# A change to a kernel

A Trainium2 kernel in raw Bass. Each change is traced through the code before it is run; then its result is given, and at the end why.

## The inputs

From the reference program:

~~~python
D_MODEL = 1024
BATCH = 1
SEQ = 1024
DEPTH = 1
GRID_W = 64
CTX_LEN = 256
A_HEADS = 4
A_DQK = 128
A_DV = 256
A_QK_WIDTH = A_HEADS * A_DQK
A_WIDTH = A_HEADS * A_DV
MLSTM_CHUNK = 128
SHORT_CONV_W = 5
B_GROUPS = 4
B_WIDTH = 1024
B_CHUNK = 128
ROWS_PER_CHUNK = B_CHUNK // GRID_W
D_FF = -(-(8 * D_MODEL) // (3 * 256)) * 256
N_MOD = 6
EPS = 1e-6
IN_SIZES = (A_QK_WIDTH, A_QK_WIDTH, A_WIDTH, A_WIDTH, 4 * A_HEADS, B_WIDTH, B_WIDTH, D_MODEL, D_MODEL)
IN_WIDTH = sum(IN_SIZES)
IN_SPLITS = tuple(int(s) for s in np.cumsum(IN_SIZES)[:-1])
kernel_name = 'hybrid_mlstm_gmlp_diffusion_block'
_drawn_inputs = setup_inputs
def setup_inputs(seed: int = 0) -> dict:
    key = jax.random.key(seed)
    ks = jax.random.split(key, 24)
    L, D = DEPTH, D_MODEL
    def nrm(k, shape, scale):
        return jax.random.normal(k, shape, jnp.float32) * scale
    gate_i = nrm(ks[11], (L, 2, A_HEADS), 0.1)
    gate_f = jnp.linspace(3.0, 6.0, A_HEADS, dtype=jnp.float32) + nrm(ks[12], (L, 2, A_HEADS), 0.1)
    gate_b = jnp.stack([gate_i, gate_f], axis=2).reshape(L, 4 * A_HEADS)
    return {
        'x': nrm(ks[0], (BATCH, SEQ, D), 1.0),
        'c': nrm(ks[1], (BATCH, D), 1.0),
        'ctx': nrm(ks[2], (BATCH, CTX_LEN, D), 1.0),
        'c_ctx': nrm(ks[3], (D,), 1.0),
        'w_ada': nrm(ks[4], (L, D, N_MOD * D), 0.5 * D ** -0.5),
        'b_ada': nrm(ks[5], (L, N_MOD * D), 0.02),
        'norm1_g': 1.0 + nrm(ks[6], (L, D), 0.1),
        'norm2_g': 1.0 + nrm(ks[7], (L, D), 0.1),
        'w_in': nrm(ks[8], (L, D, IN_WIDTH), D ** -0.5),
        'conv_w': nrm(ks[9], (L, SHORT_CONV_W, 2 * A_QK_WIDTH), SHORT_CONV_W ** -0.5),
        'conv_b': nrm(ks[10], (L, 2 * A_QK_WIDTH), 0.02),
        'gate_b': gate_b,
        'head_g': 1.0 + nrm(ks[13], (L, A_HEADS, A_DV), 0.1),
        'vnorm_g': 1.0 + nrm(ks[14], (L, B_WIDTH), 0.1),
        'w_spatial': nrm(ks[15], (L, B_GROUPS, B_CHUNK, B_CHUNK), 0.5 * B_CHUNK ** -0.5),
        'b_spatial': 1.0 + nrm(ks[16], (L, B_GROUPS, B_CHUNK), 0.1),
        'w_pa': nrm(ks[17], (L, A_WIDTH, D), A_WIDTH ** -0.5),
        'w_pb': nrm(ks[18], (L, B_WIDTH, D), B_WIDTH ** -0.5),
        'w_out': nrm(ks[19], (L, D, D), D ** -0.5),
        'w_ff1': nrm(ks[20], (L, D, D_FF), D ** -0.5),
        'w_ff3': nrm(ks[21], (L, D, D_FF), D ** -0.5),
        'w_ff2': nrm(ks[22], (L, D_FF, D), D_FF ** -0.5),
        'final_g': 1.0 + nrm(ks[23], (D,), 0.1),
    }
def setup_inputs(seed=0):
    import zlib
    import numpy as np
    out = dict(_drawn_inputs(seed))
    spreads = {}
    factors = {'ctx': 6.6,
     'c_ctx': 3.809,
     'b_ada': 2.676,
     'norm1_g': 3.007,
     'conv_b': 64.0,
     'head_g': 5.695,
     'vnorm_g': 8.0,
     'b_spatial': 4.552,
     'norm2_g': 4.788}
    for name, (base, spread) in spreads.items():
        noise = np.random.default_rng([zlib.crc32(name.encode()), seed]).standard_normal(out[name].shape)
        drawn = base * np.exp(spread * noise) if base else spread * noise
        out[name] = __import__('jax').numpy.asarray(drawn.astype(out[name].dtype))
    for name, factor in factors.items():
        out[name] = (out[name] * factor).astype(out[name].dtype)
    return out
~~~

## The kernel

This version passes the check below. Parts that the changes do not touch are left out, as marked.

~~~python
from contextlib import ExitStack
import concourse.bass as bass
from concourse import mybir
F32 = mybir.dt.float32
F32R = mybir.dt.float32r
I32 = mybir.dt.int32
ALU = mybir.AluOpType
ACT = mybir.ActivationFunctionType
AX = mybir.AxisListType.X
ds = bass.ds
P = 128
D = 1024
KT = D // P
NLAT, NCTX = 1024, 256
LT, CT = NLAT // P, NCTX // P
TT = LT + CT
HALF = 512
HEADS, DQK, DV = 4, 128, 256
L = 128
DFF = 2816
CW = 256
# ... lines 22 to 27 left out
CQ, CK, CV, CO, CG, CU, CVB, CGA, CGB = 0, 512, 1024, 2048, 3072, 3088, 4112, 5136, 6160
NEG = -1.0e30
DVA = DV + 2
QSCALE = 0.25 * DQK ** -0.5
N_H, N_V, N_U, N_O = 0, 12, 16, 18
# ... lines 33 to 40 stand in the diff
OPENS = (True, True, True, False, False, False, True)
CLOSES = (False, True, False, False, True, True, True)
# ... lines 43 to 62 left out
KH = KT // 2
GATES, GB = 8, 16
RAW_F = 16 * GB + 32
FILL = (GATES - 1, GATES + 3)
# ... lines 67 to 86 left out
    def enter(self, i, per, before=0):
# ... lines 88 to 91 left out
def build(nc, x, c, ctx, c_ctx, w_ada, b_ada, norm1_g, norm2_g, w_in, conv_w, conv_b, gate_b, head_g,
# ... lines 93 to 96 left out
    ada_v, win_v = rows_first(w_ada), rows_first(w_in)
    pa_v, pb_v, wo_v = rows_first(w_pa), rows_first(w_pb), rows_first(w_out)
    f1_v, f3_v, f2_v = rows_first(w_ff1), rows_first(w_ff3), rows_first(w_ff2)
    ya_dram = nc.dram_tensor("ya_dram", [P, KT, NLAT], F32, kind="Internal").ap()
    yb_dram = nc.dram_tensor("yb_dram", [P, KT, NLAT], F32, kind="Internal").ap()
    g_dram = nc.dram_tensor("g_dram", [P, 2 * KT, NLAT], F32, kind="Internal").ap()
# ... lines 103 to 108 stand in the diff
    w_dram = nc.dram_tensor("w_dram", [P, DU, PRODUCTS, 2, HALF], F32, kind="Internal").ap()
    es = ExitStack()
    with es:
        def sb(name, shape, dt=F32, stack=es):
            return stack.enter_context(nc.sbuf_tensor(name, shape, dt))
# ... lines 114 to 132 left out
        with ExitStack() as sM:
            with ExitStack() as tmp:
                ada_raw = [[sb(f"ada_raw{h}_{k}", [P, 2, HALF], stack=tmp) for k in range(KH)] for h in range(2)]
            R_hi = sb("R_hi", [P, KT, NLAT], F32R, sM)
# ... lines 137 to 139 left out
            R_lo = sb("R_lo", [P, KT, NLAT], F32R, sM)
# ... lines 141 to 150 left out
            whi2 = sb("whi2", [P, 2, 8 * CW], F32R, sM)
# ... lines 152 to 154 left out
            wlo2 = sb("wlo2", [P, 2, 8 * CW], F32R, sM)
            with ExitStack() as sH:
                ctx_hi = sb("ctx_hi", [P, KT, NCTX], F32R, sH)
                ctx_lo = sb("ctx_lo", [P, KT, NCTX], F32R, sH)
# ... lines 159 to 164 left out
                with ExitStack() as s1:
                    mask = sb("mask", [P, 2, L], stack=s1)
                    G5 = sb("G5", [P, 5, 8, TT], stack=s1)
                    nMB = sb("nMB", [P, 2, NLAT], stack=s1)
                    hc = sb("hc", [P, 5, 2, TT], stack=s1)
                    cwh = sb("cwh", [P, 2, 6], stack=s1)
                    hgh = sb("hgh", [P, 2], stack=s1)
# ... lines 172 to 179 stand in the diff
                    with ExitStack() as tmp:
                        gate_out32 = sb("gate_out32", [P, GN], stack=tmp)
                    Cst = sb("Cst", [P, 2, 2, DVA], stack=s1)
# ... lines 183 to 198 left out
            with ExitStack() as sU:
                with ExitStack() as s3:
                    V = sb("V", [P, LT, D], stack=s3)
# ... lines 202 to 240 left out
        with ExitStack() as sF:
# ... lines 242 to 291 left out
                T_hi.append(sb(f"T_hi{n}", [P, KH, HALF], F32R, sF))
                T_lo.append(sb(f"T_lo{n}", [P, KH, HALF], F32R, sF))
# ... lines 294 to 299 stand in the diff
        def xs_at(t):
            return xs[:, (t + LT // 2) % LT, :]
# ... lines 302 to 310 left out
        M_FILL = (((0, 1), 0, 0), ((2, 3), 0, 0), ((4,), 0, 1), ((5,), 0, 1), ((6,), 0, 1), ((4,), 1, 4), ((5,), 1, 4),
# ... lines 312 to 342 left out
            return h32[:, k % 3 * TT * P:(k % 3 + 1) * TT * P]
        def h_ctx(k):
# ... lines 345 to 350 stand in the diff
        def update_bank(j, d):
            bank = d if j == 1 else 2 + d
            return PM[:, bank * HALF:bank * HALF + DVA - 1]
# ... lines 354 to 358 left out
        consts = sem("consts")
# ... lines 360 to 363 left out
        ada_late = [sem(f"ada_late{n}") for n in range(2)]
# ... lines 365 to 368 left out
        tile_done = sem("tile_done")
        slot_free = [sem(f"slot_free{s}") for s in range(2)]
# ... lines 371 to 382 left out
        adarow_ready = sem("adarow_ready")
        adacol_done = sem("adacol_done")
# ... lines 385 to 387 left out
        h_lo = sem("h_lo")
# ... lines 389 to 397 left out
        gcol_done = sem("gcol_done")
# ... lines 399 to 417 left out
        h_written = sem("h_written")
# ... lines 419 to 492 left out
        out_done = sem("out_done")
        eps_at, eps_half_at = rs[:, 3, 14:15], rs[:, 3, 15:16]
# ... lines 495 to 500 stand in the diff
        def _(sp):
            def load_modulation(half, k, landed):
# ... lines 503 to 510 left out
            def load(n, *sources):
                for half in range(2):
                    for view, col, width in sources:
                        sp.lower_ap_dma(view[:, 4 * half:4 * half + 4, ds(col, width)])
                    sp.wait_ge(w_ready[half], n + 1)
                    at = 0
                    for view, col, width in sources:
                        dst = raw[half][:, :].rearrange("p (k n) -> p k n", k=4)[:, :, at:at + width]
                        sp.dma_start(dst, view[:, 4 * half:4 * half + 4, ds(col, width)])\
                            .then_inc(raw_in[half], 16)
                        at += width
            def load_half(half, *sources):
                sp.wait_ge(w_ready[half], 1)
                at = 0
                for view, col, width in sources:
                    dst = raw[half][:, :].rearrange("p (k n) -> p k n", k=4)[:, :, at:at + width]
# ... lines 527 to 557 left out
            def load_rows(n, block_no):
                for half in range(2):
                    sp.lower_ap_dma(f2_v[:, ds(block_no * 2 + half, 1), :])
                    sp.wait_ge(w_ready[half], n + 1)
# ... lines 562 to 572 stand in the diff
                sp.dma_start(ya_dram[:, ds(h * 2, 2), :], sgo[:, :, :]).then_inc(spill, 16)
            sp.wait_ge(vecT, 1)
            sp.wait_ge(rows_ready, 1)
            load_half(0, (win_v, CQ, DQK), (win_v, CK, DQK))
# ... lines 577 to 589 stand in the diff
            spill_ya(HEADS - 1)
            load(N_V + 3, (win_v, CVB + 3 * CW, CW))
# ... lines 592 to 603 left out
            sp.wait_ge(spill, 16 * HEADS + 1)
# ... lines 605 to 727 left out
        def _(pool):
# ... lines 729 to 755 left out
            pool.wait_ge(h_lo, 2 * KT)
# ... lines 757 to 760 left out
            nc.gpsimd.memset(zer[:, :], 0.0).then_inc(consts, 1)
            nc.gpsimd.memset(ones[:, :], 1.0).then_inc(consts, 1)
            nc.gpsimd.memset(mpv[:, :], 0.0).then_inc(consts, 1)
            pool.wait_ge(gates_mm, len(GATE_MOVES))
            own.link(nc.gpsimd.memset(mask[:, :, :], 0.0))
            for d, sign in ((0, 1), (1, -1)):
                nc.gpsimd.affine_select(out=mask[:, d, :], in_=mask[:, d, :], compare_op=ALU.is_ge, fill=NEG,
                                        base=0, pattern=[[sign, L]], channel_multiplier=-sign)\
                    .then_inc(consts, 1)
            for pad in (slice(0, PAD), slice(PAD + NLAT, 2 * PAD + NLAT)):
# ... lines 771 to 777 stand in the diff
                pool.dma_start(m_dram[:, at].rearrange("o (h n) -> (o h) n", h=HEADS), rows).then_inc(gate_in, 16)
# ... lines 779 to 783 left out
            def weigh(h):
# ... lines 785 to 791 left out
                for d in range(2):
# ... lines 793 to 798 stand in the diff
                pool.wait_ge(nm_ready, h * 2 + 2)
                load_maxima(h + 1)
            weigh(HEADS - 1)
            pool.wait_ge(spill, 16 * HEADS + 1)
# ... lines 803 to 811 left out
            pool.wait_ge(tile_done, T_U)
# ... lines 813 to 930 left out
        def _(act):
            own = Chain(act, act_own)
            def split_hi(raw_at, buf, free=None, scaled=None, halves=(0, 1)):
                if free is not None:
                    act.wait_ge(tile_done, free)
                for half in halves:
                    if scaled is None:
                        act.wait_ge(raw_in[half], raw_at)
                    else:
                        act.wait_ge(w2_scaled, scaled + half)
                    nc.scalar.activation(whi[buf][:, half * 4 * CW:(half + 1) * 4 * CW], raw[half][:, :],
                                         ACT.Copy).then_inc(hi_done, 1)
# ... lines 943 to 973 left out
            for k in range(KT):
                if k == 3:
                    split_hi(32, A, halves=(1,))
                if k == KH:
                    act.wait_ge(ada_mm, KT)
                    nc.scalar.activation(mod_row_buf[1], mod_row_bank, ACT.Copy).then_inc(adarow_ready, 1)
# ... lines 980 to 982 left out
                if k % 2 == 1:
                    if k >= 3:
                        act.wait_ge(h_lo, 2 * (k - 3) + 1)
# ... lines 986 to 988 left out
                nc.scalar.activation(ctx_hi[:, k, :], xnT[:, k, 0:NCTX], ACT.Identity, scale=a1[:, 1, k:k + 1],
# ... lines 990 to 996 stand in the diff
            def kc_out(T):
# ... lines 998 to 1009 stand in the diff
                act.wait_ge(conv_done, h * 3 + (which + 1))
                nc.scalar.activation(dst, src, ACT.Tanh, scale=0.5).then_inc(th_done, 1)
            def weights_b(h):
                act.wait_ge(small_in, h * 32 + 32)
                act.wait_ge(qk_ready, h * 2 + 2)
                for d in range(2):
                    for t in range(LT):
                        at = slice(t * L, (t + 1) * L)
                        i = nc.scalar.activation(WB[:, d, at], nMB[:, d, at], ACT.Exp,
                                                 bias=hc[:, 3, d, CT + t:CT + t + 1])
                i.then_inc(wb_ready, 1)
            def weights_d(h):
                act.wait_ge(nm_ready, h * 2 + 2)
                for d in range(2):
                    for t in range(LT):
                        at = PAD + t * L
                        i = nc.scalar.activation(work[:, d, at:at + L], work[:, d, at:at + L], ACT.Exp,
                                                 bias=hc[:, 0, d, CT + t:CT + t + 1])
# ... lines 1028 to 1037 stand in the diff
                for n, t in enumerate((4, 3, 5, 2, 6, 1, 7, 0)):
                    act.wait_ge(h_written, h * 16 + (10 + n // 2 * 2))
# ... lines 1040 to 1045 left out
            nc.scalar.activation(frow[0:4, :], PM[64:68, GC:GC + TT * P], ACT.Copy).then_inc(f_copied, 1)
            nc.scalar.activation(frow[32:36, 0:NCTX], PM[96:100, GC + NCTX - 1:GC - 1:-1], ACT.Copy)\
# ... lines 1048 to 1102 stand in the diff
            for i in range(2):
                for t in range(LT):
                    if i == 0 and t == 2:
                        act.wait_ge(spill, 16 * HEADS + 1)
                    if t in (2, 5):
                        split_next(2 * i + t // 3 + (N_V + 2), 2 * (1 - i) + t // 3, T_V + LT if i else None)
                    act.wait_ge(tile_done, i * LT + (T_V + t + 1))
                    nc.scalar.activation(V[:, t, i * HALF:(i + 1) * HALF], held[0][t % 4], ACT.Gelu_apprx_tanh)\
                        .then_inc(slot_free[t % 4 // 2], 1)
                    if i == 1:
                        act.wait_ge(slot_free[t % 4 // 2], T_V // 2 + LT // 2 + t // 4 * 2 + t % 2 + 2)
# ... lines 1114 to 1116 left out
            for q in range(0, 4, 2):
                nc.scalar.activation(Tr_hi[:, q:q + 2, :], Tacc[:, q:q + 2, :], ACT.Copy).then_inc(sums_hi_d, 1)
            act.wait_ge(wspT_done, 1)
            nc.scalar.activation(wspT[:, :, :], PM[:, HALF:2 * HALF].rearrange("p (g t) -> p g t", g=4),
                                 ACT.Copy).then_inc(sums_hi_d, 1)
# ... lines 1122 to 1392 left out
        def _(dve):
# ... lines 1394 to 1406 left out
            def split_lo(n, buf, halves=(0, 1)):
                for half in halves:
                    at = slice(half * 4 * CW, (half + 1) * 4 * CW)
                    dve.wait_ge(hi_done, n * 2 + (half + 1))
                    v.tensor_tensor(wlo[buf][:, at], raw[half][:, :], whi[buf][:, at].bitcast(F32),
                                    ALU.subtract).then_inc(w_ready[half], 1)
            def split_lo_piece(n, buf, piece):
                half, at = piece // 4, slice(piece * CW, (piece + 1) * CW)
                dve.wait_ge(hi_done, n * 2 + (half + 1))
                i = v.tensor_tensor(wlo[buf][:, at], raw[half][:, piece % 4 * CW:(piece % 4 + 1) * CW],
                                    whi[buf][:, at].bitcast(F32), ALU.subtract)
                if piece % 4 == 3:
                    i.then_inc(w_ready[half], 1)
            def split_lo_half(n, buf, half):
                at = slice(half * 4 * CW, (half + 1) * 4 * CW)
                dve.wait_ge(hi_done, n * 2 + (half + 1))
                v.tensor_tensor(wlo[buf][:, at], raw[half][:, :], whi[buf][:, at].bitcast(F32), ALU.subtract)\
                    .then_inc(w_ready[half], 1)
# ... lines 1425 to 1484 left out
            for k in range(KT):
# ... lines 1486 to 1488 left out
                if k >= 3:
                    dve.wait_ge(h_lo, 2 * k - 4)
# ... lines 1491 to 1501 left out
                v.tensor_tensor(R_lo[:, k, :], h_lat(k), R_hi[:, k, :].bitcast(F32), ALU.subtract).then_inc(h_lo, 1)
                dve.wait_ge(h_ready, k + k // 2 + 2 if k % 2 == 0 else k + k // 2 + 2)
                dve.wait_ge(h_hi, 2 * k + 2)
                v.tensor_tensor(ctx_lo[:, k, :], h_ctx(k), ctx_hi[:, k, :].bitcast(F32), ALU.subtract)\
# ... lines 1506 to 1512 stand in the diff
                v.tensor_copy(cwh[:, 0, :].unsqueeze(2), taps[:, :, ds(h, 1)])
                own.link(v.tensor_copy(cwh[:, 1, :].unsqueeze(2), taps[:, :, ds(h + HEADS, 1)]))
            def conv(dst, src, which, width):
                own.link(v.tensor_scalar(dst, src[:, 0:width], cwh[:, which, 1:2], cwh[:, which, 0:1],
                                         ALU.mult, ALU.add))
                for m in range(1, TAPS):
                    i = v.scalar_tensor_tensor(out=dst, in0=src[:, m:m + width],
                                               scalar=cwh[:, which, m + 1:m + 2], in1=dst,
                                               op0=ALU.mult, op1=ALU.add)
                    if m < TAPS - 1:
# ... lines 1523 to 1529 stand in the diff
            dve.wait_ge(gate_in, 16 * 5)
            v.tensor_scalar(urow[0:4, :], PM[0:4, GC:GC + TT * P], gb[0:4, 0:1], None, ALU.add)
            v.tensor_scalar(urow[32:36, 0:NCTX], PM[32:36, GC + NCTX - 1:GC - 1:-1], gb[32:36, 0:1], None, ALU.add)
            own.link(v.tensor_scalar(urow[32:36, NCTX:], PM[32:36, GC + TT * P - 1:GC + NCTX - 1:-1],
                                     gb[32:36, 0:1], None, ALU.add))
            dve.wait_ge(f_copied, 3)
# ... lines 1536 to 1544 stand in the diff
            dve.wait_ge(consts, 7)
            for j in range(TT):
                at = slice(j * L, (j + 1) * L)
# ... lines 1548 to 1574 left out
            def tile_gates():
                dve.wait_ge(gcol_done, 1)
# ... lines 1577 to 1589 left out
                dve.wait_ge(consts, 14)
            def columns_of(h):
                v.tensor_copy(hc[:, :, :, :],
# ... lines 1593 to 1601 stand in the diff
                own.link(v.scalar_tensor_tensor(out=qT[:, :], in0=WB[:, 0, :], scalar=1.0, in1=qT[:, :],
# ... lines 1603 to 1609 left out
            def attend(h):
# ... lines 1611 to 1626 left out
                for j in range(TT):
                    for d in range(2):
                        if j == TT - 1:
                            continue
                        bank = update_bank(j, d)
                        dve.wait_ge(dc_done, h * 18 + (2 * j + d + 1))
                        if j == 0:
                            v.tensor_copy(Cst[:, d, 1, 0:DVA - 1], bank).then_inc(c_ready, 1)
                        else:
                            dve.wait_ge(c_ready, h * 18 + (2 * j + d - 1))
                            t = tile_of(d, j)
                            v.scalar_tensor_tensor(out=Cst[:, d, (j + 1) % 2, 0:DVA - 1],
                                                   in0=Cst[:, d, j % 2, 0:DVA - 1], scalar=hc[:, 4, d, t:t + 1],
                                                   in1=bank, op0=ALU.mult, op1=ALU.add).then_inc(c_ready, 1)
# ... lines 1641 to 1647 stand in the diff
                    dve.wait_ge(num_done, h * 16 + (2 * (j - CT) + 2))
# ... lines 1649 to 1652 left out
                    for d, t in ((0, t0), (1, t1)):
                        bank = PM[:, d * HALF:d * HALF + DV] if j % 2 else PD[d][:, 0:DV]
                        if j - CT < LT // 2:
                            v.tensor_scalar(Hh[:, t - CT, :], bank, den[:, 2, d:d + 1], None, ALU.mult)\
                                .then_inc(h_written, 1)
                        else:
# ... lines 1659 to 1682 stand in the diff
                columns_of(h)
                taps_of(h)
                dve.wait_ge(head_cols, h + 1)
# ... lines 1686 to 1692 stand in the diff
            for q in range(4):
# ... lines 1694 to 1705 left out
            dve.wait_ge(act_own, TT - 1 + HEADS * LT + LT)
# ... lines 1707 to 2084 left out
        def _(pe):
            mm = nc.tensor.matmul
            def ready(n, half):
                pe.wait_ge(w_ready[half], n + 2)
# ... lines 2089 to 2092 left out
            def channels(s, n, buf, m, hi, lo, dst=None, done=tile_done, ks=range(KT)):
                w = [q[buf][:, :].rearrange("p (k n) -> p k n", k=KT)[:, :, m * P:(m + 1) * P]
                     for q in (whi, wlo)]
                width = NCTX if hi is ctx_hi else HALF
                dst = PD[s] if dst is None else dst
                for k in ks:
                    if k % 4 == 0:
                        ready(n, k // 4)
                    for step, (wk, src) in enumerate(((w[0], hi), (w[0], lo), (w[1], hi))):
                        for e, part in enumerate(halves(src, k)):
                            i = mm(dst[:, e * HALF:e * HALF + width], wk[:, k, :], part,
                                   start=(k == 0 and step == 0), stop=(k == KT - 1 and step == 2))
                if ks[-1] == KT - 1:
                    i.then_inc(done, 1)
            def tokens(s, n, buf, hi, lo, tiles, wait=None):
                w = [q[buf][:, :].rearrange("p (k n) -> p k n", k=KT) for q in (whi, wlo)]
                for e, t in enumerate(tiles):
                    at = slice(t * P, (t + 1) * P)
                    for k in range(KT):
                        if k % 4 == 0:
                            ready(n, k // 4)
                        if wait is not None:
                            wait(k)
                        for step, (src, wk) in enumerate(((hi, w[0]), (hi, w[1]), (lo, w[0]))):
                            i = mm(PD[s][:, e * HALF:e * HALF + CW], src[:, k, at], wk[:, k, :],
                                   start=(k == 0 and step == 0), stop=(k == KT - 1 and step == 2))
                i.then_inc(tile_done, 1)
# ... lines 2120 to 2211 left out
            def gate_columns():
                pe.wait_ge(row_ready, 1)
                for t in range(TT):
                    mm(PM[:, 16 * t:16 * t + 16], gstk[:, t * P:(t + 1) * P], gsel[:, :], start=True, stop=True)
                mm(PM[:, 160:320], ones[:, :], dg[:, :, :, :].rearrange("p k r j -> p (k r j)"),
                   start=True, stop=True).then_inc(gcol_done, 1)
            def v_tile(i, t):
                pe.wait_ge(slot_free[t % 4 // 2], T_V // 2 + max(4 * i + t // 4 * 2 + t % 2, 1))
                w = [q[:, :, :].rearrange("p b (k n) -> p k b n", k=KT) for q in ((whi2, wlo2), (wo_hi2, wo_lo2))[i]]
                dst = held[0][t % 4].rearrange("p (b n) -> p b n", b=2)
                for k in range(KT):
# ... lines 2223 to 2225 left out
                    for step, (src, wk) in enumerate(((R_hi, w[0]), (R_hi, w[1]), (R_lo, w[0]))):
                        last = mm(dst, src[:, k, t * P:(t + 1) * P], wk[:, k, :, :],
                                  start=(k == 0 and step == 0), stop=(k == KT - 1 and step == 2))
                last.then_inc(tile_done, 1)
            def v_part(t, b, ks=range(KT)):
                if b == 0 and ks[0] == 0:
                    pe.wait_ge(slot_free[t // 2], T_V // 2 + 1)
                w = [q[:, b, :].rearrange("p (k n) -> p k n", k=KT) for q in (whi2, wlo2)]
                for k in ks:
                    if k % 4 == 0:
                        ready(N_V + b, k // 4)
                    for step, (src, wk) in enumerate(((R_hi, w[0]), (R_hi, w[1]), (R_lo, w[0]))):
                        last = mm(held[0][t][:, b * CW:(b + 1) * CW], src[:, k, t * P:(t + 1) * P], wk[:, k, :],
# ... lines 2239 to 2284 stand in the diff
                            continue
                        t = tile_of(d, j)
# ... lines 2287 to 2293 left out
                           start=True, stop=True).then_inc(dc_done, 1)
                    if j < CT:
# ... lines 2296 to 2302 stand in the diff
                    def past(d, bank, lat):
                        pe.wait_ge(c_ready, h * 18 + (2 * j + d - 1))
# ... lines 2305 to 2315 left out
                    else:
                        for d in range(2):
# ... lines 2318 to 2327 stand in the diff
                        for t in range(2):
                            v_part(t, 0, ks)
# ... lines 2330 to 2332 left out
                for m in range(2):
                    for t in range(LT):
# ... lines 2335 to 2340 stand in the diff
            head(HEADS - 1, last=True)
            def free(T):
                pe.wait_ge(slot_free[T % 2], T // 2 + 1)
# ... lines 2344 to 2349 left out
            pe.wait_ge(pm_free, 2 * HEADS + 2)
            pe.wait_ge(small_in, 32 * HEADS + 32)
# ... lines 2352 to 2354 left out
            def mod_sums():
                pe.wait_ge(sums_ready, 2)
                for q in range(4):
                    for n, part in enumerate((Tr_hi, Tr_lo)):
                        for e in range(2):
                            last = mm(PM[0:4, (2 + e) * HALF:(3 + e) * HALF], pick_r[:, q, :],
# ... lines 2361 to 2579 left out
~~~

## The check

Each version is built for the chip and then run in the instruction-level simulator with its race detector on. The run must end, and the outputs must be finite and agree with the reference within bounds. A version can fail by a data race, a semaphore race, a deadlock, NaN or inf, wrong values, a read of memory that it has not written, or a refusal by the build. The simulator fills memory that was never written with NaN and refuses most reads of bytes that still belong to an earlier tile. The race detector takes semaphore waits and drains, with what follows from them, as order. Queue order serves between TensorE's matmuls and transposes, except in the row-tile case below; on another engine it does not order a compute instruction's write after an earlier compute instruction's read, whatever the distance. It also counts as data races, when nothing orders them, two engines on one PSUM bank and 32-partition quadrant, reads included; two matmuls from different row tiles of one tiling mode into one bank and quadrant; and two Pool instructions in which different Q7 cores both read or both write the same 16 partitions, the cores being counted from each operand's start partition. A wait on an engine's compute instruction covers its earlier compute instructions. Most reads of SBUF or PSUM bytes last written under another tensor's name are refused, padding included.

## Change 1, to the kernel above

~~~diff
--- before.py
+++ after.py
@@ -33,8 +33,10 @@
 T_H, T_V, T_U, T_P1 = 0, 40, 56, 64
 GN = (NLAT + NCTX) // 4
 GATE_MOVES = (((0, 0, 256), (1, 0, 320), (3, 0, 320)), ((0, 256, 320), (2, 128, 320)), ((2, 0, 128),))
-HT = 10
-A, B = 0, 1
+HT = 5
+VT = 2 * (LT + CT)
+A, B, VA, VB = 0, 1, 4, 5
+V_BANK = (2, 3, 0, 1) * 4 + (2, 3, 2, 3)
 LINKS_H = 50
 MAGIC = float(0x5F3759DF)
 BANK_OF = (0, 2, 1, 0, 1, 0, 3)
@@ -103,6 +105,7 @@
     xs_dram = nc.dram_tensor("xs_dram", [P, LT, D], F32, kind="Internal").ap()
     mod_dram = nc.dram_tensor("mod_dram", [4, D], F32, kind="Internal").ap()
     yT_dram = nc.dram_tensor("yT_dram", [P, 2, 4, KH, HALF], F32, kind="Internal").ap()
+    v_dram = nc.dram_tensor("v_dram", [P, HEADS, TT * DVA], F32, kind="Internal").ap()
     m_dram = nc.dram_tensor("m_dram", [1, 2 * HEADS * NLAT], F32, kind="Internal").ap()
     f_dram = nc.dram_tensor("f_dram", [P, NBLK, NLAT], F32, kind="Internal").ap()
     fs_dram = nc.dram_tensor("fs_dram", [P, DU, 4, 2, HALF], F32, kind="Internal").ap()
@@ -172,8 +175,11 @@
                     den = sb("den", [P, 4, 2], stack=s1)
                     work = sb("work", [P, 2, NLAT + 2 * PAD], stack=s1)
                     kcraw = sb("kcraw", [P, NCTX + 2 * PAD], stack=s1)
+                    kT = sb("kT", [P, TT * P], stack=s1)
+                    with ExitStack() as tmp:
+                        vw_hi = sb("vw_hi", [P, 2, 8 * CW], F32R, tmp)
+                        vw_lo = sb("vw_lo", [P, 2, 8 * CW], F32R, tmp)
                     qT = sb("qT", [P, NLAT], stack=s1)
-                    kT = sb("kT", [P, TT * P], stack=s1)
                     WB = sb("WB", [P, 2, NLAT], stack=s1)
                     ktok = sb("ktok", [P, TT, DQK], stack=s1)
                     vaug = sb("vaug", [P, TT, DVA], stack=s1)
@@ -294,6 +300,10 @@
             g2B = sb("g2B", [P, D], stack=sF)
         whi = [q[:, b, :] for q in (whi2, wo_hi2) for b in range(2)]
         wlo = [q[:, b, :] for q in (wlo2, wo_lo2) for b in range(2)]
+        whi += [vw_hi[:, b, :] for b in range(2)]
+        wlo += [vw_lo[:, b, :] for b in range(2)]
+        v_stage = [nMB[:, :, :].rearrange("p d n -> p (d n)")[:, s * 2 * DVA:(s + 1) * 2 * DVA]
+                   .rearrange("p (h n) -> p h n", h=2) for s in range(3)]
         PDs = es.enter_context(nc.psum_tensor("PD", [P, 4 * HALF], F32))
         PD = [PDs[:, s * 2 * HALF:(s + 1) * 2 * HALF] for s in range(2)]
         PM = es.enter_context(nc.psum_tensor("PM", [P, 4 * HALF], F32))
@@ -345,6 +355,7 @@
             return h_all(k)[:, 0:NCTX]
         def h_lat(k):
             return h_all(k)[:, NCTX:]
+        V_FREED = [(3, 2)[b // 2] + sum(q // 2 == b // 2 for q in V_BANK[0:n + 1]) for n, b in enumerate(V_BANK)]
         held = [[PD[0][:, 0:HALF], PD[0][:, HALF:], PD[1][:, 0:HALF], PD[1][:, HALF:]],
                 [PM[:, n * HALF:(n + 1) * HALF] for n in range(4)]]
         wide = [PD[0][:, :], PD[1][:, :], PM[:, 0:2 * HALF], PM[:, 2 * HALF:]]
@@ -495,6 +506,8 @@
         last_at = [rs[:, 1, 12 + i:13 + i] for i in range(4)]
         last_half_at = [rs[:, 2, 12 + i:13 + i] for i in range(4)]
         root_d = cth_ready
+        v_stored, of_stored = (ada_late[0], adarow_ready, adacol_done), (16 * KH, 2, 2)
+        v_in, of_late = ada_late[1], 16 * KH
         sums_in, sums_out, place_in = x_in[LT], x_in[LT + 1], ada_in[0:PRODUCTS]
         block = es.enter_context(nc.Block())
         @block.sync
@@ -562,11 +575,14 @@
                     dst = raw[half][:, :].rearrange("p (o n) -> p o n", o=1)
                     sp.dma_start(dst, f2_v[:, ds(block_no * 2 + half, 1), :]).then_inc(raw_in[half], 16)
             def load_qk(h):
-                load(h * 3, (win_v, h * DQK + CQ, DQK), (win_v, h * DQK + CK, DQK))
-            def load_v(h):
-                load(h * 3 + 1, (win_v, h * DV + CV, CW))
+                load(h * 2 + 4, (win_v, h * DQK + CQ, DQK), (win_v, h * DQK + CK, DQK))
+            def load_v(b):
+                load(b + 1, (win_v, b * CW + CV, CW))
             def load_o(h):
-                load(h * 3 + 2, (win_v, h * DV + CO, CW))
+                load(h * 2 + 5, (win_v, h * DV + CO, CW))
+            def load_values(h):
+                sp.lower_ap_dma(v_dram[:, ds(h, 1), :])
+                sp.dma_start(vaug[:, :, :].rearrange("p t n -> p (t n)").unsqueeze(1), v_dram[:, ds(h, 1), :])                    .then_inc(v_in, 16)
             def spill_ya(h):
                 sp.lower_ap_dma(ya_dram[:, ds(h * 2, 2), :])
                 sp.wait_ge(pm_free, h * 2 + 4)
@@ -577,13 +593,19 @@
             for k in range(KT):
                 load_modulation(1, k, ada_late[k // KH])
             load_half(1, (win_v, CQ, DQK), (win_v, CK, DQK))
-            load_v(0)
+            for b in range(4):
+                load_v(b)
+            load_o(0)
+            sp.wait_ge(tile_done, 3 + TT)
+            for s in range(3):
+                sp.wait_ge(v_stored[s], of_stored[s] + 16 * len(range(s, VT, 3)))
+            load_values(0)
             with sp.Fori(0, HEADS - 1) as h:
-                load_o(h)
                 load_qk(h + 1)
-                load_v(h + 1)
+                load_o(h + 1)
+                sp.wait_ge(h_written, h * 16 + 16)
+                load_values(h + 1)
                 spill_ya(h)
-            load_o(HEADS - 1)
             load(N_V, (win_v, CVB, DQK), (win_v, CVB + DQK, DQK))
             load(N_V + 1, (win_v, CVB + CW, CW))
             load(N_V + 2, (win_v, CVB + 2 * CW, CW))
@@ -771,7 +793,9 @@
                 nc.gpsimd.memset(work[:, :, pad], 0.0).then_inc(consts, 1)
             for pad in (slice(0, PAD), slice(PAD + NCTX, 2 * PAD + NCTX)):
                 nc.gpsimd.memset(kcraw[:, pad], 0.0).then_inc(consts, 1)
-            nc.gpsimd.memset(vaug[:, :, DV:DVA], 1.0).then_inc(consts, 1)
+            for s in range(3):
+                i = nc.gpsimd.memset(v_stage[s][:, :, DV:DVA], 1.0)
+            i.then_inc(consts, 1)
             pool.wait_ge(rows_made, 1)
             for d, rows in ((0, nM[0:4, :]), (1, nMr[32:36, :])):
                 at = slice(d * HEADS * NLAT, (d + 1) * HEADS * NLAT)
@@ -793,6 +817,8 @@
                     nc.gpsimd.tensor_tensor(WB[:, d, :], WB[:, d, :], qT[:, :], ALU.mult)\
                         .then_inc(qw_ready, 1)
             pool.wait_ge(gate_in, 16 * 7)
+            for s in range(3):
+                pool.wait_ge(v_stored[s], of_stored[s] + 16 * len(range(s, VT, 3)))
             load_maxima(0)
             with pool.Fori(0, HEADS - 1) as h:
                 weigh(h)
@@ -990,7 +1016,8 @@
                                      bias=b1[:, 1, k:k + 1]).then_inc(h_hi, 1)
             act.wait_ge(gate_k, KT)
             nc.scalar.activation(gate_out32[:, :], PM[:, HALF:HALF + GN], ACT.Copy).then_inc(gate_copied, 1)
-            split_hi(48, B)
+            act.wait_ge(h_lo, 2 * KT)
+            split_hi(48, VA)
             def q_out(T, m):
                 act.wait_ge(tile_done, T + 1 + m)
                 nc.scalar.activation(work[:, m, PAD:PAD + NLAT], PD[m][:, :], ACT.Copy).then_inc(slot_free[m], 1)
@@ -998,12 +1025,17 @@
                 act.wait_ge(tile_done, T + 3)
                 nc.scalar.activation(kcraw[:, PAD:PAD + NCTX], PD[0][:, 0:NCTX], ACT.Copy)\
                     .then_inc(slot_free[0], 1)
-            def v_out(T, n):
-                s = (3 + n) % 2
-                act.wait_ge(tile_done, T + (4 + n))
-                nc.scalar.activation(vaug[:, 2 * n:2 * n + 2, 0:DV],
-                                     PD[s][:, :].rearrange("p (t n) -> p t n", t=2)[:, :, 0:DV],
-                                     ACT.Copy).then_inc(slot_free[s], 1)
+            def v_out(n):
+                pair, t, bank = n // TT, n % TT, V_BANK[n]
+                act.wait_ge(tile_done, 3 + n + 1)
+                if n == 0:
+                    act.wait_ge(consts, 14)
+                if n >= 3:
+                    act.wait_ge(v_stored[n % 3], of_stored[n % 3] + 16 * (n // 3))
+                nc.scalar.activation(v_stage[n % 3][:, :, 0:DV], held[0][bank].rearrange("p (h n) -> p h n", h=2),
+                                     ACT.Copy).then_inc(slot_free[bank // 2], 1)
+                act.wait_ge(slot_free[bank // 2], V_FREED[n])
+                act.dma_start(v_dram[:, 2 * pair:2 * pair + 2, t * DVA:(t + 1) * DVA], v_stage[n % 3][:, :, :]).then_inc(v_stored[n % 3], 16)
             def tanh_of(h, which):
                 dst, src = ((WB[:, 0, :], qT[:, :]), (WB[:, 1, :], kT[:, NCTX:]),
                             (junkH[:, :], kT[:, 0:NCTX]))[which]
@@ -1028,10 +1060,10 @@
                 i.then_inc(d_ready, 1)
             def o_out(h, T, m):
                 act.wait_ge(spill, h * 16 + 1)
-                act.wait_ge(tile_done, T + (9 + m))
+                act.wait_ge(tile_done, T + (4 + m))
                 nc.scalar.activation(sgo[:, m, :], PD[m][:, :], ACT.Tanh, scale=0.5).then_inc(slot_free[m], 1)
             def o_gain(h, m):
-                act.wait_ge(slot_free[m], h * 5 + 6)
+                act.wait_ge(slot_free[m], (h * 3 + 12, h * 2 + 15)[m])
                 nc.scalar.activation(sgo[:, m, :], sgo[:, m, :], ACT.Identity, scale=hgh[:, m:m + 1],
                                      bias=hgh[:, m:m + 1]).then_inc(sgo_ready, 1)
             def squares(h):
@@ -1048,55 +1080,57 @@
                 .then_inc(f_copied, 1)
             nc.scalar.activation(frow[32:36, NCTX:], PM[96:100, GC + TT * P - 1:GC + NCTX - 1:-1], ACT.Copy)\
                 .then_inc(f_copied, 1)
+            split_hi(64, VB)
             act.wait_ge(sig_arg, 1)
             own.link(nc.scalar.activation(lrow[:, :], lrow[:, :], ACT.Exp, scale=-1.0))
             nc.scalar.activation(lrow[:, :], lrow[:, :], ACT.Ln, bias=1.0).then_inc(sig_ln, 1)
             act.wait_ge(consts, 14)
-            kc_out(T_H)
-            v_out(T_H, 0)
-            split_hi(64, A, T_H + 3)
-            tanh_of(0, 0)
-            for n in range(1, 5):
-                v_out(T_H, n)
+            kc_out(0)
+            for n in range(4):
+                v_out(n)
+            split_hi(80, A, 3)
+            for n in range(4, 6):
+                v_out(n)
+            split_hi(96, B)
             act.wait_ge(exp_arg, 1)
             nc.scalar.activation(G5[:, 1, :, :], G5[:, 1, :, :], ACT.Exp).then_inc(g5_ready, 1)
             nc.scalar.activation(G5[:, 2, :, :], G5[:, 2, :, :], ACT.Exp, scale=-1.0).then_inc(g5_ready, 1)
             nc.scalar.activation(G5[:, 4, :, :], G5[:, 4, :, :], ACT.Exp).then_inc(g5_ready, 1)
+            for n in range(6, 11):
+                v_out(n)
+            tanh_of(0, 0)
+            v_out(11)
             tanh_of(0, 1)
             tanh_of(0, 2)
-            o_out(0, T_H, 0)
-            o_gain(0, 0)
-            weights_b(0)
-            weights_d(0)
-            o_out(0, T_H, 1)
-            split_hi(96, A)
-            o_gain(0, 1)
+            for n in range(12, VT - 2):
+                v_out(n)
+            act.wait_ge(gcol_done, 2)
+            split_hi(112, B)
+            for n in range(VT - 2, VT):
+                v_out(n)
+            def head_end(h, T):
+                split_hi(h * 48 + 144, A, T + 3)
+                weights_b(h)
+                o_out(h, T, 0)
+                weights_d(h)
+                o_gain(h, 0)
+                o_out(h, T, 1)
+                split_hi(h * 48 + 160, B)
+                o_gain(h, 1)
+            head_end(0, VT)
             squares(0)
-            split_hi(112, B)
             with act.Fori(1, HEADS) as h:
-                T = h * HT + T_H
+                T = h * HT + VT
                 q_out(T, 0)
                 q_out(T, 1)
                 kc_out(T)
                 tanh_of(h, 0)
-                v_out(T, 0)
                 tanh_of(h, 1)
                 tanh_of(h, 2)
-                split_hi(h * 64 + 64, A, T + 3)
-                for n in range(1, 4):
-                    v_out(T, n)
-                weights_b(h)
-                v_out(T, 4)
-                weights_d(h)
-                o_out(h, T, 0)
-                o_gain(h, 0)
-                o_out(h, T, 1)
-                split_hi(h * 64 + 96, A)
-                o_gain(h, 1)
+                head_end(h, T)
                 own.enter(h, LT, 1)
                 squares(h)
                 own.leave(HEADS)
-                split_hi(h * 64 + 112, B)
             act.wait_ge(pm_free, 10)
             nc.scalar.activation(junkH[:, 0:1], one1[:, :], ACT.Gelu_apprx_tanh)
             act.wait_ge(pm_free, 10)
@@ -1506,7 +1540,7 @@
                     .then_inc(h_lo, 1)
                 if k == 3:
                     split_lo(N_H, A, (1,))
-            split_lo(N_H + 1, B)
+            split_lo(1, VA)
             def taps_of(h):
                 v.tensor_scalar(hgh[:, :], cols2[:, ds(h * 2, 2)], 0.5, None, ALU.mult)
                 taps = cols[:, 80:128].rearrange("p (m t) -> p m t", t=8)
@@ -1523,7 +1557,7 @@
                         own.link(i)
                 i.then_inc(conv_done, 1)
             def conv_q(h):
-                dve.wait_ge(slot_free[0], h * 5 + 2)
+                dve.wait_ge(slot_free[0], 2 if isinstance(h, int) else h * 3 + 10)
                 conv(qT[:, :], work[:, 0, :], 0, NLAT)
             dve.wait_ge(gates_mm, len(GATE_MOVES))
             dve.wait_ge(rows_zero, 2)
@@ -1536,9 +1570,7 @@
             own.link(v.tensor_scalar(frow[:, :], frow[:, :], gb[:, 1:2], None, ALU.add))
             v.scalar_tensor_tensor(out=lrow[:, :], in0=frow[:, :], scalar=-1.0, in1=frow[:, :],
                                    op0=ALU.mult, op1=ALU.max).then_inc(sig_arg, 1)
-            dve.wait_ge(consts, 14)
-            taps_of(0)
-            conv_q(0)
+            split_lo(2, VB)
             dve.wait_ge(sig_ln, 1)
             own.link(v.scalar_tensor_tensor(out=frow[:, :], in0=frow[:, :], scalar=0.0, in1=lrow[:, :],
                                             op0=ALU.min, op1=ALU.subtract))
@@ -1593,9 +1625,9 @@
                               G5[:, :, :, :].rearrange("p g (d h) t -> p g d (h t)", d=2)[:, :, :, ds(h * TT, TT)])\
                     .then_inc(head_cols, 1)
             def conv_k(h):
-                dve.wait_ge(slot_free[1], h * 5 + 2)
+                dve.wait_ge(slot_free[1], 2 if isinstance(h, int) else h * 2 + 14)
                 conv(kT[:, NCTX:], work[:, 1, :], 1, NLAT)
-                dve.wait_ge(slot_free[0], h * 5 + 3)
+                dve.wait_ge(slot_free[0], 3 if isinstance(h, int) else h * 3 + 11)
                 conv(kT[:, 0:NCTX], kcraw[:, :], 1, NCTX)
             def silu_qk(h):
                 dve.wait_ge(th_done, h * 3 + 1)
@@ -1641,7 +1673,7 @@
                     if j < CT:
                         continue
                     if j < CT + 4:
-                        split_lo_piece(h * 3 + (N_H + 3), A, j - CT)
+                        split_lo_piece(h * 2 + 7, B, j - CT)
                     t0, t1 = tile_of(0, j), tile_of(1, j)
                     floor = hc[:, 2, :, :].rearrange("p d t -> p (d t)")[:, t0:TT + t1 + 1:TT + t1 - t0]
                     bden = PM[:, DV:DV + HALF + 1:HALF] if j % 2 else PDs[:, DV:DV + 2 * HALF + 1:2 * HALF]
@@ -1659,24 +1691,29 @@
                             v.scalar_tensor_tensor(out=Hh[:, t - CT, :], in0=bank, scalar=den[:, 2, d:d + 1],
                                                    in1=Hh[:, t - CT, :], op0=ALU.mult, op1=ALU.add)\
                                 .then_inc(h_written, 1)
-                split_lo_half(h * 3 + (N_H + 3), A, 1)
+                split_lo_half(h * 2 + 7, B, 1)
                 dve.wait_ge(act_own, h * LT + (TT - 1 + LT))
                 rsqrt(LT, DV)
                 for t in range(LT):
                     i = v.tensor_scalar(Hh[:, t, :], Hh[:, t, :], rs[:, 2, t:t + 1], None, ALU.mult)
                 i.then_inc(hn_ready, 1)
-                split_lo(h * 3 + (N_H + 4), B)
                 dve.wait_ge(yt_done, h + 1)
                 for m in range(2):
                     dve.wait_ge(sgo_ready, h * 2 + (m + 1))
                     v.tensor_tensor(sgo[:, m, :], PM[:, m * NLAT:(m + 1) * NLAT], sgo[:, m, :], ALU.mult)\
                         .then_inc(pm_free, 1)
-            split_lo(2, A)
+            split_lo(3, A)
+            split_lo(4, B)
             tile_gates()
             columns_of(0)
+            taps_of(0)
+            dve.wait_ge(tile_done, 3 + TT)
+            conv_q(0)
             conv_k(0)
             dve.wait_ge(head_cols, 1)
             silu_qk(0)
+            split_lo(5, B)
+            split_lo(6, A)
             attend(0)
             with dve.Fori(1, HEADS) as h:
                 own.enter(h, LINKS_H, 1)
@@ -1686,7 +1723,7 @@
                 conv_q(h)
                 conv_k(h)
                 silu_qk(h)
-                split_lo(h * 3 + 2, A)
+                split_lo(h * 2 + 6, A)
                 attend(h)
                 own.leave(HEADS)
             split_lo(N_V + 2, 2)
@@ -2239,46 +2276,62 @@
                                   start=(k == 0 and step == 0), stop=(k == KT - 1 and step == 2))
                 if b == 1:
                     last.then_inc(tile_done, 1)
+            def v_product(n, bs, done):
+                pair, t, bank = n // TT, n % TT, V_BANK[n]
+                w = [q[:, :, :].rearrange("p b (k n) -> p k b n", k=KT) for q in ((vw_hi, vw_lo), (whi2, wlo2))[pair]]
+                dst = held[0][bank].rearrange("p (b n) -> p b n", b=2)[:, bs, :]
+                src_hi, src_lo = (ctx_hi, ctx_lo) if t < CT else (R_hi, R_lo)
+                at = slice(t * P, (t + 1) * P) if t < CT else slice((t - CT) * P, (t - CT + 1) * P)
+                pe.wait_ge(slot_free[bank // 2], max(V_FREED[n] - 2, (3, 2)[bank // 2]))
+                for k in range(KT):
+                    if k % 4 == 0:
+                        for b in range(bs.start, bs.stop):
+                            ready(1 + 2 * pair + b, k // 4)
+                    for step, (src, wk) in enumerate(((src_hi, w[0]), (src_hi, w[1]), (src_lo, w[0]))):
+                        last = mm(dst, src[:, k, at], wk[:, k, bs, :],
+                                  start=(k == 0 and step == 0), stop=(k == KT - 1 and step == 2))
+                if done is not None:
+                    last.then_inc(done, 1)
+            def values_first():
+                pe.wait_ge(slot_free[0], 2)
+                channels(0, 0, A, 1, ctx_hi, ctx_lo)
+                both, left, right = slice(0, 2), slice(0, 1), slice(1, 2)
+                for n in range(4):
+                    v_product(n, left, None)
+                for n in range(4):
+                    v_product(n, right, tile_done)
+                for n in range(4, VT - 2):
+                    if n == 6:
+                        gate_columns()
+                    v_product(n, both, tile_done)
+                v_product(VT - 2, right, None)
+                v_product(VT - 1, right, gcol_done)
+                v_product(VT - 2, left, tile_done)
+                v_product(VT - 1, left, tile_done)
             def head(h, first=False, last=False):
-                def free(c):
-                    pe.wait_ge(slot_free[c % 2], h * 5 + (c // 2 + 1))
-                n = h * 3 + N_H
-                free(2)
-                channels(0, n, A, 1, ctx_hi, ctx_lo)
-                free(3)
-                tokens(1, n + 1, B, ctx_hi, ctx_lo, (0, 1))
-                for p in range(4):
-                    free(4 + p)
-                    tokens(p % 2, n + 1, B, R_hi, R_lo, (2 * p, 2 * p + 1))
-                if first:
-                    gate_columns()
-                    free(8)
-                    channels(0, n + 2, A, 0, R_hi, R_lo)
-                    free(9)
-                    channels(1, n + 2, A, 1, R_hi, R_lo, ks=range(0, KH))
+                n = h * 2 + 5
+                if not first:
+                    pe.wait_ge(slot_free[0], h * 3 + 10)
+                    channels(0, h * 2 + 4, A, 1, ctx_hi, ctx_lo)
+                pe.wait_ge(slot_free[0], h * 3 + 11)
+                channels(0, n, B, 0, R_hi, R_lo)
                 pe.wait_ge(qk_ready, h * 2 + 2)
                 pe.wait_ge(pm_free, h * 2 + 2)
                 for t in range(TT):
                     at = t * P if t < CT else NLAT + (t - CT) * P
                     i = nc.tensor.transpose(PM[:, at:at + P], kT[:, t * P:(t + 1) * P], ident[:, :])
                 i.then_inc(ktr_done, 1)
-                if first:
-                    channels(1, n + 2, A, 1, R_hi, R_lo, ks=range(KH, KT))
-                else:
-                    free(8)
-                    channels(0, n + 2, A, 0, R_hi, R_lo)
+                pe.wait_ge(slot_free[1], h * 2 + 14)
+                channels(1, n, B, 1, R_hi, R_lo, ks=range(0, KH))
                 pe.wait_ge(ktok_ready, h * 2 + 1)
                 for t in range(LT):
                     i = mm(PM[:, t * L:(t + 1) * L], kT[:, NCTX + t * L:NCTX + (t + 1) * L],
                            qT[:, t * L:(t + 1) * L], start=True, stop=True)
                 i.then_inc(s_done, 1)
-                if not first:
-                    free(9)
-                    channels(1, n + 2, A, 1, R_hi, R_lo)
+                channels(1, n, B, 1, R_hi, R_lo, ks=range(KH, KT))
                 pe.wait_ge(ktok_ready, h * 2 + 2)
                 pe.wait_ge(kw_ready, h * 2 + 2)
-                for s in range(2):
-                    pe.wait_ge(slot_free[s], h * 5 + 5)
+                pe.wait_ge(v_in, h * 16 + (of_late + 16))
                 for j in range(TT):
                     for d in range(2):
                         if j == TT - 1:
@@ -2296,7 +2349,7 @@
                         continue
                     def own_chunk(d, bank, lat, t):
                         if j == CT:
-                            pe.wait_ge(slot_free[d], h * 5 + 6)
+                            pe.wait_ge(slot_free[d], (h * 3 + 12, h * 2 + 15)[d])
                         if j > CT + 1:
                             pe.wait_ge(h_written, h * 16 + (2 * (j - CT) + d - 3))
                         mm(bank, work[:, d, PAD + lat:PAD + lat + L], vaug[:, t, 0:DVA - 1], start=True, stop=False)
@@ -2318,10 +2371,8 @@
                             own_chunk(d, banks[d], lats[d], tiles[d])
                             past(d, banks[d], lats[d])
                 if not last:
-                    for m in range(2):
-                        pe.wait_ge(h_written, h * 16 + (13 + m))
-                        free(10 + m)
-                        channels(m, n + 3, A, m, R_hi, R_lo)
+                    pe.wait_ge(h_written, h * 16 + 13)
+                    channels(0, h * 2 + 6, A, 0, R_hi, R_lo)
                 else:
                     pe.wait_ge(h_written, h * 16 + 14)
                     for ks in (range(KH), range(KH, KT)):
@@ -2335,6 +2386,10 @@
                         at = m * NLAT + t * P
                         i = nc.tensor.transpose(PM[:, at:at + P], Hh[:, t, m * P:(m + 1) * P], ident[:, :])
                 i.then_inc(yt_done, 1)
+                if not last:
+                    pe.wait_ge(h_written, h * 16 + 14)
+                    channels(1, h * 2 + 6, A, 1, R_hi, R_lo)
+            values_first()
             head(0, first=True)
             with pe.Fori(1, HEADS - 1) as h:
                 head(h)
~~~

### Trace

1. Hunks in order.
   - HT 10→5; VT=20; buffers VA, VB=4, 5; V_BANK of 20 entries.
   - New v_dram.
   - kT moves ahead of a tmp scope holding vw_hi/vw_lo, which share bytes with qT onward.
   - whi/wlo gain two entries; v_stage is three slots in nMB; V_FREED is added.
   - ada_late, adarow_ready and adacol_done are reused as v_stored/v_in.
   - SP: renumbered loads, load_values.
   - Pool: ones go to v_stage instead of vaug; waits before load_maxima.
   - ACT: v_out reshaped with a DMA, raw_in and slot_free renumbered, head_end.
   - DVE: split order, conv_q(0) moved, waits renumbered.
   - PE: v_product, values_first, head rewritten.

2. Weight numbering. n=0 qk(0) in A, 1–4 value blocks in VA, VB, A, B, 5 o(0) in B, then qk(h)=2h+4 in A and o(h)=2h+5 in B; o(3)=11, and N_V=12 follows. raw_in after each: 32, 48, 64, 80, 96, 112, 144, 160, 192, 208. ACT uses 48, 64, 80, 96, 112, `h*48+144`, `h*48+160`; at h=3 these are 288 and 304, which are N_V (two sources) and N_V+1. The DVE order 1 VA, 2 VB, 3 A, 4 B, 5 B, 6 A, 7 B matches hi_done. At h=3, `split_lo(h*2+6, A)` is 12 and the pieces are 13 into B. It agrees.

3. tile_done. Two q and one kc give 3. Products 0–3 (right) give 4, products 4–17 give 14, and the lefts of 18 and 19 give 2: 23. Head 0 adds o, o, q, q: 27. Head 1 starts with kc=28; T=25, so q_out waits 26 and 27, kc_out 28, o_out 29 and 30. The end of head 3's o is 40=T_V.

4. slot_free. Bases are 3 and 2 after q_out and kc_out. V_BANK gives slot 0 eight and slot 1 twelve: 11 and 14. o_out(0) makes 12 and 15, matching o_gain's `(h*3+12, h*2+15)`. Head 1: q_out makes 13 and 16, kc_out 14, matching conv_q's 13, conv_k's 16 and 14. After head 3 both are 21, as the following V code wants (T_V//2+1).

5. Do products overwrite an unread bank? n=0: max(3-2, 2)=2, q_out of PD[1] done. n=2: max(4-2, 3)=3, kc_out done. n=4 on bank 2: 5-2=3, v_out(0) done. n=18 on bank 2: 13-2=11=V_FREED[16]. The last trip n=19 waits 12=V_FREED[17]. ACT reads one bank while PE writes another, so no collision. In products 0–3 the right half's start clears the bank's written bits after the left half is complete; by the Trainium skill's PSUM page only bits are cleared, not data, so the left values survive.

6. Overlap of vw with other tiles. Each is 16,384 B, 32,768 in all. qT 4096 + WB 8192 + ktok 5120 + vaug 10,320 = 27,728, so vw_lo[VB] (24,576–32,767) also covers gate_out32 (1280 B) and Cst. Could split_lo(2, VB) destroy gate_out32 early? It stands after `dve.wait_ge(gates_mm, len(GATE_MOVES))`, so the gate matmuls have finished. Cst is first written in attend(0), after `dve.wait_ge(tile_done, 3 + TT)`. The last bytes, about 900, fall on a tile of the omitted lines 183–198, which cannot be checked.

7. Is vw still being read when qT, WB or vaug is written? Pair 0 is products 0–9, and tile_done 13 is product 9. conv_q(0) and SP's load_values(0) both wait 13; tanh into WB waits conv_done. PE is in order, so all vw reads have ended. Earlier h32 uses end with the added `act.wait_ge(h_lo, 2 * KT)`.

8. A and B reuse. split_hi(80, A, 3) follows kc. split_hi(112, B) follows gcol_done 2, posted by the right of product 19, after the right of 18. split_hi(144, A, 23) follows the last lefts. split_hi(160, B) follows o_out m=1, tile_done 25. DVE's lo writes wait hi_done, which carries this order.

9. Staging. Pool's ones memset of v_stage posts consts, total still 14, and v_out(0) waits 14. v_out(n≥3) waits its slot's DMA: n=3 is 64+16, n=4 is 2+16, n=19 is 2+96. The DMA starts after `slot_free >= V_FREED[n]`, so the copy has landed. One DMA per semaphore is in flight, as the Trainium skill's DMA page demands. The totals are 7, 7, 6 DMAs; SP and Pool wait all before reading v_dram or overwriting nMB. The stage uses 6192 of nMB's 8192 B. v_dram rows are filled over 2 heads × 258 per tile, and vaug takes 2580 including its ones.

10. vaug reuse: load_values(h+1) waits h_written h*16+16, after every numerator; the state updates precede those on PE. v_in is 64+16(h+1), matching `h*16 + (of_late + 16)`. The old uses of these semaphores lie before h; the printed k==KH copy raises adarow_ready and the chain to products passes it, though its other count is in omitted lines.

11. Deadlock hunt. ACT split_hi(64, VB) precedes sig_arg; SP's load 2 needs split_lo(1), earlier on DVE. split_hi(96, B) needs split_lo(3), after row work; DVE's row work needs sig_ln, already sent. tile_gates needs gcol_done 1, which PE posts before product 6, needing only row_ready and v_out(0), v_out(1). ACT then waits exp_arg, reachable. tanh_of(0,0) needs tile_done 13: product 9 needs v_out(5). Product 19's right needs v_out(17), which stands before the gcol_done 2 wait. split_lo(6) needs raw_in 144, from w_ready 7 (split_lo(5)), whose ACT half is earlier. No ring appears.

12. Head end. channels(0) of the next q waits h_written h*16+13, the j=8 d=0 read of PD[0]; channels(1) waits 14. The dropped slot_free waits are covered by own_chunk's j==CT wait. Is work overwritten early? q_out follows these channels, behind every own_chunk matmul.

13. Weighing: every count lands on its constant and no ring or unordered access was found. The riskiest access is vw_lo[VB] over gate_out32, closed by the gates_mm wait; the last bytes, past Cst, remain unseen. The forecast is a pass.

Verdict before the run: it passes the check (chance of passing: 80 in 100).

### Result

The version passed the check. It also gave the right result on a Trainium2 chip.

## Why change 1 passed

A near version failed with a semaphore race:

~~~text
SemaphoreRace: Activation (I-1642) waits for semaphore $121 ada_late0 >= 80, which can be met by Activation (I-1631) (incremented it to 80) and also by Activation (I-1639) (incremented it to 112): on hardware the wait may pass after either.
~~~

From that version to this one:

~~~diff
--- before.py
+++ after.py
@@ -507,5 +507,6 @@
         last_half_at = [rs[:, 2, 12 + i:13 + i] for i in range(4)]
         root_d = cth_ready
-        v_stored, v_in, of_late = ada_late[0], ada_late[1], 16 * KH
+        v_stored, of_stored = (ada_late[0], adarow_ready, adacol_done), (16 * KH, 2, 2)
+        v_in, of_late = ada_late[1], 16 * KH
         sums_in, sums_out, place_in = x_in[LT], x_in[LT + 1], ada_in[0:PRODUCTS]
         block = es.enter_context(nc.Block())
@@ -597,5 +598,6 @@
             load_o(0)
             sp.wait_ge(tile_done, 3 + TT)
-            sp.wait_ge(v_stored, of_late + 16 * VT)
+            for s in range(3):
+                sp.wait_ge(v_stored[s], of_stored[s] + 16 * len(range(s, VT, 3)))
             load_values(0)
             with sp.Fori(0, HEADS - 1) as h:
@@ -816,5 +818,6 @@
                         .then_inc(qw_ready, 1)
             pool.wait_ge(gate_in, 16 * 7)
-            pool.wait_ge(v_stored, of_late + 16 * VT)
+            for s in range(3):
+                pool.wait_ge(v_stored[s], of_stored[s] + 16 * len(range(s, VT, 3)))
             load_maxima(0)
             with pool.Fori(0, HEADS - 1) as h:
@@ -1029,9 +1032,9 @@
                     act.wait_ge(consts, 14)
                 if n >= 3:
-                    act.wait_ge(v_stored, of_late + 16 * (n - 2))
+                    act.wait_ge(v_stored[n % 3], of_stored[n % 3] + 16 * (n // 3))
                 nc.scalar.activation(v_stage[n % 3][:, :, 0:DV], held[0][bank].rearrange("p (h n) -> p h n", h=2),
                                      ACT.Copy).then_inc(slot_free[bank // 2], 1)
                 act.wait_ge(slot_free[bank // 2], V_FREED[n])
-                act.dma_start(v_dram[:, 2 * pair:2 * pair + 2, t * DVA:(t + 1) * DVA], v_stage[n % 3][:, :, :]).then_inc(v_stored, 16)
+                act.dma_start(v_dram[:, 2 * pair:2 * pair + 2, t * DVA:(t + 1) * DVA], v_stage[n % 3][:, :, :]).then_inc(v_stored[n % 3], 16)
             def tanh_of(h, which):
                 dst, src = ((WB[:, 0, :], qT[:, :]), (WB[:, 1, :], kT[:, NCTX:]),
~~~

The riskiest place is the ring of three stages in `v_out`. Without a wait, ACT could overwrite `v_stage[n % 3]` while the DMA of trip n-3 is still reading it, and up to three such DMAs are in flight. The wait `act.wait_ge(v_stored[n % 3], of_stored[n % 3] + 16 * (n // 3))` closes it. Each slot has its own semaphore, so the next DMA on it is issued only after that wait. n=3 waits for 80 on `ada_late[0]`, n=4 for 18, n=19 for 98.

The near version posted all DMAs to `ada_late[0]` and waited `of_late + 16 * (n - 2)`, which is 80 at n=3. Three DMAs raise 64 to 112. The message says that the wait for 80 can be met by I-1631 or by I-1639, which brought the count to 112; these are likely the first and third stage DMAs. So 80 does not prove that DMA 0 is finished.

The deciding rule comes from the message and from the Trainium skill's DMA page: sixteen engines finish independently, so a wait that counts only some of the DMAs in flight needs a semaphore that the others do not raise, unless their increments are ordered after the wait or after the counted ones. On a chip, the near version could let ACT overwrite slot 0 during its read (not run).

The trace in hindsight. The forecast was right. Step 9 decided it: it ran n=3 as 64+16, n=4 as 2+16 and n=19 as 2+96, and found one DMA in flight per semaphore, which is the near version's fault removed. Recounted: the split into 7, 7 and 6 DMAs, `tile_done` 23 and 40, `slot_free` 11/14 and 21/21, and `raw_in` 288 and 304 all hold. Left-out lines or names carry parts of step 6 (who reads `gate_out32`, the last bytes past Cst), step 7 (the place of `h32`) and step 10 (the bases of 2). The simulator's pass settles those for the checker; the chip run gave the right result.

To carry over. When a change stages data through several buffers with DMAs in flight together, check that each slot's reuse waits for a count which no uncounted increment can help to reach, unless it is ordered after the wait or after the counted increments (a semaphore per slot gives this here), and recount each slot's starting value and totals.
